# A change to a kernel

A Trainium2 kernel in raw Bass for eight cores. Each change is traced through the code before it is run; then its result is given, and at the end why.

## The inputs

From the reference program:

~~~python
D_MODEL = 1024
BATCH = 1
SEQ = 512
DEPTH = 1
MEM_LEN = 256
N_BRANCH = 3
CONV_WIDTH = D_MODEL // 2
CONV_TAPS = 3
SSM_WIDTH = D_MODEL // 2
SSM_GROUP = 16
SSM_GROUPS = SSM_WIDTH // SSM_GROUP
SSM_STATE = 64
XATTN_HEADS = 4
XATTN_HEAD_DIM = 128
XATTN_WIDTH = XATTN_HEADS * XATTN_HEAD_DIM
D_FF = 4 * D_MODEL
GATE_COLS = N_BRANCH * D_MODEL
IN_COLS = GATE_COLS + 3 * CONV_WIDTH + SSM_WIDTH + XATTN_WIDTH
ALPHA = (2.0 * DEPTH) ** 0.25
BETA = (8.0 * DEPTH) ** -0.25
LN_EPS = 1e-5
DT_MIN = 1e-3
DT_MAX = 1e-1
kernel_name = "hybrid_gated_conv_s5_xattn_deepnorm"
~~~

The reference program's inputs, by name, type and shape, before any split over the cores:

~~~text
x: float32 [1, 512, 1024]
mem: float32 [1, 256, 1024]
w_in: float32 [1, 1024, 5632]
b_gate: float32 [1, 3072]
conv_w: float32 [1, 3, 512]
w_conv_out: float32 [1, 512, 1024]
ssm_lam_re: float32 [1, 32, 64]
ssm_lam_im: float32 [1, 32, 64]
ssm_log_dt: float32 [1, 32]
ssm_b_re: float32 [1, 32, 64, 16]
ssm_b_im: float32 [1, 32, 64, 16]
ssm_c_re: float32 [1, 32, 16, 64]
ssm_c_im: float32 [1, 32, 16, 64]
ssm_d: float32 [1, 512]
w_glu: float32 [1, 512, 2048]
w_kv: float32 [1, 1024, 1024]
w_xattn_out: float32 [1, 512, 1024]
w_out: float32 [1, 1024, 1024]
ln1_g: float32 [1, 1024]
ln1_b: float32 [1, 1024]
w_up: float32 [1, 1024, 4096]
b_up: float32 [1, 4096]
w_down: float32 [1, 4096, 1024]
b_down: float32 [1, 1024]
ln2_g: float32 [1, 1024]
ln2_b: float32 [1, 1024]
~~~

## The kernel

This version passes the check below. Parts that the changes do not touch are left out, as marked.

~~~python
import math
from collections import namedtuple
from contextlib import ExitStack
import numpy as np
import concourse.bass as bass
from concourse import mybir
F32 = mybir.dt.float32
F32R = mybir.dt.float32r
I32 = mybir.dt.int32
ALU = mybir.AluOpType
ACT = mybir.ActivationFunctionType
AX = mybir.AxisListType
CORES = 8
P = 128
S, D, M = 512, 1024, 256
OWN = S // CORES
PREFIX = S - OWN
HALF = D // 2
KD = D // P
CW = D // 2
CB = CW // P
HEADS = CB
MT = M // P
GCH, NST = 16, 64
PAIRS = CW // GCH // 2
BP = PAIRS // CB
CHUNK = P
CHUNKS = S // CHUNK
LAST0 = 3 * CHUNK
OWN0 = PREFIX
D_FF = 4 * D
FP = D_FF // D
ALPHA = 2.0 ** 0.25
EPS = 1e-5
SCALE = float(P) ** -0.5
GATE_COLS = 3 * D
CONV_COL, U_COL, Q_COL = GATE_COLS, GATE_COLS + 3 * CW, GATE_COLS + 4 * CW
UNIT = 2048
SLOTS = 10
PARTS = [("x0", 1), ("u0", 1), ("x1", 1), ("u1", 1), ("ch", 4), ("g0", 4), ("g1", 4), ("bq", 4), ("mem", 1), ("kv", 4),
         ("g2", 4), ("conv", 2), ("xo", 2), ("glub", 2), ("glua", 2), ("out", 4), ("up", 4 * FP), ("down", 4 * FP)]
FIRST = {}
N_UNITS = 0
# ... lines 44 to 46 left out
U_ROOM, MEM_ROOM, KV_ROOM = SLOTS, SLOTS + 1, SLOTS + 3
ROOMS = {FIRST["glub"]: U_ROOM, FIRST["glua"]: MEM_ROOM, FIRST["glua"] + 1: MEM_ROOM + 1, FIRST["up"] + 4: KV_ROOM}
N_PLACES = SLOTS + len(ROOMS)
PLACE = []
_turns = list(range(SLOTS))
for _n in range(N_UNITS):
    PLACE.append(ROOMS[_n] if _n in ROOMS else _turns.pop(0))
    _turns.append(PLACE[-1])
HALF_UNIT = UNIT // 2
SPLIT_BUFS = 3
SPLIT_UNITS = [FIRST["u1"]] + [FIRST["ch"] + i for i in range(4)] + [FIRST["kv"] + i for i in range(4)]
N_DVE_HALVES = 2 * 5
BU_AT = 4
DIRECT = [n for n in range(N_UNITS) if n not in SPLIT_UNITS + [FIRST["x0"], FIRST["x1"], FIRST["mem"]]]
def used(n):
    return DIRECT.index(n) + 1
def half_of(name, kt):
    if name == "u1":
        return kt // 2
    return 2 * SPLIT_UNITS.index(FIRST[name]) + kt
LAM_RE, LAM_IM, LOG_DT = 0, PAIRS, 2 * PAIRS
B_RE = 3 * PAIRS
B_IM = B_RE + PAIRS * GCH
D_SKIP = B_IM + PAIRS * GCH
TAPS = D_SKIP + CB
B_UP = TAPS + 3 * CB
IDENT = B_UP + D_FF // P
STEPS = IDENT + P
N_PARAMS = STEPS + CHUNK
B_DOWN, LN_ROWS = 6, 8
BIAS_ROWS = 16
UNREAD = {ACT.Exp: 41, ACT.Gelu_apprx_tanh: 42, ACT.Sigmoid: 43, ACT.Sqrt: 44}
MAGIC = 1.5 * 2.0 ** 23
LOG2E = 1.0 / math.log(2.0)
LN2_HI, LN2_LO = 0.693359375, math.log(2.0) - 0.693359375
TWO_PI_1 = 6.28125
TWO_PI_2 = round((2 * math.pi - TWO_PI_1) * 2 ** 19) / 2.0 ** 19
TWO_PI_3 = 2 * math.pi - TWO_PI_1 - TWO_PI_2
ANGLE_MAX = 1.0e5
TURN = 2 * 3.1415925
DT, MAG, ANG, TURNS, T1, T2, T3, T4, KR, KI, RDEN, A128R, A128I, A64R, A64I = range(15)
SIN, COS = range(2)
SEMAPHORES = """
    rates_in params_in c_in bias_in
    unit_used half_used hi_ready lo_ready kv_lo u0_hi u0_lo x_hi x_lo xo_ready mem_hi mem_lo
    u_out k_out k_T kT_out v_out bt_done bt_out uo_T uo_out e_done e_out m_done m_read acc_used
    c_out cz_ready cz_T conv_read z_ready bq_out bq_T bqT_out bu_done bu_read
    gates_out scores_done neg_max exps_done probs_ready probs_T pT_out o_done o_out
    states_ready y_done y_ready ys_ready gb_out merged m_T mT_out
    gain_done gain_out ln_stats ln_mixed var_ready sd_ready x1_ready x1_T x1T_out
    hpre_ready h_T relu_act h_ready result_ready
    angles sines bd_ready powers_ready mag_ready zeros_ready quarter_ready alpha_ready mixers_ready c_ready
    dve_chain pool_chain
""".split()
def build(nc, xu_in, xT_in, mem_in, units_in, params_in, c_in, bias_in, out):
    with ExitStack() as stack:
        def sbuf(name, *dims, dt=F32):
            return stack.enter_context(nc.sbuf_tensor(name, [P, *dims], dt))
        def two_turns(first, then, n):
            with nc.sbuf_tensor(first, [P, n], F32R) as parts:
                pass
            return parts, sbuf(then, n)
        def part(region, at, *dims):
            n = int(np.prod(dims))
            flat = region[:, at:at + n]
            if len(dims) == 1:
                return flat
            names = "abcd"[:len(dims)]
            return flat.rearrange(f"p ({' '.join(names)}) -> p {' '.join(names)}", **dict(zip(names[1:], dims[1:])))
        KS = KD // 2
        W1 = PAIRS * (OWN + 1)
        N_DECAYS = 4 * W1
        ring = sbuf("ring", SLOTS, UNIT)
# ... lines 120 to 129 left out
        bd_room = sbuf("bd_room", 2 * PAIRS * 2 * GCH)
# ... lines 131 to 140 left out
        ps = stack.enter_context(nc.psum_tensor("ps", [P, 8, 512], F32))
        xh, xl = (part(x_parts, i * KS * S, KS, S) for i in range(2))
        x3h, x3l = (part(x_parts, 2 * KS * S + i * KS * P, KS, P) for i in range(2))
        E = [part(x_room, c * PAIRS * CHUNK, PAIRS, CHUNK) for c in range(2)]
# ... lines 145 to 148 left out
        x0h, x0l = (part(x0_parts, i * KS // 2 * S, KS // 2, S) for i in range(2))
# ... lines 150 to 152 left out
        u0_parts = w_hi[SPLIT_BUFS - 1], w_lo[SPLIT_BUFS - 1]
# ... lines 154 to 160 left out
        C = part(split_room, next(late), 2, PAIRS, 2 * GCH)
# ... lines 162 to 166 left out
        places = [ring[:, i, :] for i in range(SLOTS)] + [u_room[:]]
# ... lines 168 to 178 left out
        BT = part(bu_room, 0, 2, CB, P)
        b_tmp = part(bu_room, 0, 4, PAIRS, GCH)
        uOwn = part(uo_room, 0, CW)
        cy = part(uo_room, 0, 2, CB, OWN)
        c_rows, cz_rows = (part(bu_room, 2 * CB * P + i * CW, CW) for i in range(2))
        ident, steps = (params[:, c:c + P] for c in (IDENT, STEPS))
        avg, diff = mixers[:, 0, :], mixers[:, 1, :]
        nmax, rmax, rsum, rinv = (small[:, 2 * i:2 * i + 2] for i in range(4))
        bn6, mv, mix = small[:, 8:14], small[:, 14:16], small[:, 16:19]
        ve, sd, ry, rt = (small[:, 20 + i:21 + i] for i in range(4))
        eps = small[:, 24:26]
        quarter = small[:, 26:28]
        s = namedtuple("Semaphores", SEMAPHORES)(*[stack.enter_context(nc.semaphore(n)) for n in SEMAPHORES])
        def several(name, n):
            return [stack.enter_context(nc.semaphore(f"{name}{i}")) for i in range(n)]
        unit_in, first_in = several("unit_in", N_PLACES), several("first_in", 2)
        last_in, out_in = several("last_in", 5), several("out_in", 2)
        U_BANK, C_BANK, H_BANK, CZ_BANK, UO_BANK, BT_BANK = 0, 4, 5, 4, 0, (0, 1)
        E_BANK, M_BANK, BU_BANK, B_BANK, Q_BANK, BQT_BANK = (0, 1), (2, 4), 2, 6, 7, 0
        K_BANK, V_BANK, KT_BANK, S_BANK, PT_BANK, O_BANK = (1, 6), (7, 0), (1, 7), 0, 7, 0
        GATE_BANK, YA_BANK, Y_BANK, YC_BANK, GA_BANK, GB_BANK = (6, 5, 5), 2, 3, 4, 5, 1
        MT_BANK, OUT_BANK, GAIN_BANK, LN_BANK, X1T_BANK = 7, 6, (0, 3, 4, 0), (7, 1), 5
        UP_BANK, HT_BANK, DOWN_BANK = (0, 1, 3, 6), ((7, 5), (4, 0)), 2
        def bank(i):
            return ps[:, i, :]
        def states_of(first, n):
            return ps[:, first:first + 2, :].rearrange("p a n -> p (a n)").rearrange("p (q n) -> p q n", n=n)[:, 0:PAIRS, :]
        def bu_of(c):
            return ps[:, BU_BANK:BU_BANK + BP, c * CB * OWN:(c + 1) * CB * OWN].rearrange("p a (b t) -> p b a t", t=OWN)
        def by_pair(a):
            return a.rearrange("p (b a) t -> p b a t", a=BP)
        def raw_half(n, i):
            return places[PLACE[n]][:, i * HALF_UNIT:(i + 1) * HALF_UNIT]
        def first_x(i):
            return places[i][:, 0:HALF_UNIT].rearrange("p (t n) -> p t n", n=S)
        def first_w(i):
            return places[i][:, HALF_UNIT:UNIT]
        def first_x_cols(cols):
            return ring[:, 0:2, 0:HALF_UNIT].rearrange("p a (t n) -> p a t n", n=S)[:, :, :, cols]
        def by_load(a):
            return a.rearrange("p (a t) n -> p a t n", a=2)
        def raw_kts(n, cols):
            return places[PLACE[n]].rearrange("p (t n) -> p t n", n=cols)
        def landed(engine, n):
            if n in (FIRST["x0"], FIRST["u0"]):
                engine.wait_ge(first_in[0], 16)
                engine.wait_ge(first_in[1], 16)
            else:
                engine.wait_ge(unit_in[PLACE[n]], 16 * PLACE[2:n + 1].count(PLACE[n]))
        block = stack.enter_context(nc.Block())
        @block.tensor
        def _(pe):
            def unit(n):
                landed(pe, n)
                return places[PLACE[n]]
            def transpose(dst, src):
                return pe.transpose(dst, src, ident)
            def own_x(kt):
                return xo[:, kt, :]
            def mm3(dst, lhs, rhs, start, stop):
                pe.matmul(dst, lhs[0], rhs[0], start=start, stop=False)
                pe.matmul(dst, lhs[0], rhs[1], start=False, stop=False)
                return pe.matmul(dst, lhs[1], rhs[0], start=False, stop=stop)
            def split_half(i):
                if i < N_DVE_HALVES:
                    pe.wait_ge(s.lo_ready, i + 1)
                else:
                    pe.wait_ge(s.kv_lo, i - N_DVE_HALVES + 1)
                return w_hi[i % SPLIT_BUFS], w_lo[i % SPLIT_BUFS]
            def cut(parts, at):
                return [a[:, at] for a in parts]
            def halves(b, rows, w, start, stop):
                for h in range(2):
                    last = pe.matmul(ps[h * OWN:(h + 1) * OWN, b, :], rows, w[:, h * HALF:(h + 1) * HALF], start=start, stop=stop)
                return last
            def add_rows(b, row, start, stop):
                for h in range(2):
                    last = pe.matmul(ps[h * OWN:(h + 1) * OWN, b, :], ident[:, row + h:row + h + 1].broadcast_to([P, OWN]), biases[:],
                                     start=start, stop=stop)
                return last
            def stream(name, b, rows, kts, first=0, bias=None, start=True, end=True):
                if bias is not None:
                    add_rows(b, bias, True, False)
                for kt in range(kts):
                    n = FIRST[name] + first + kt // 2
                    if n == N_UNITS - 1 and kt % 2:
                        for i in range(2):
                            pe.wait_ge(last_in[3 + i], 16)
                            cols = slice(i * HALF // 2, (i + 1) * HALF // 2)
                            w = raw_half(n, 1)[:, i * HALF:(i + 1) * HALF]
                            for h in range(2):
                                last = pe.matmul(ps[h * OWN:(h + 1) * OWN, b, cols], rows(kt), w[:, h * HALF // 2:(h + 1) * HALF // 2],
                                                 start=False, stop=i == 1)
                        last.then_inc(s.unit_used, 1)
                        return last
                    if n >= N_UNITS - 2:
                        pe.wait_ge(last_in[kt - kts + 4], 16)
                        w = raw_half(n, kt % 2)
                    else:
                        w = unit(n)[:, (kt % 2) * D:(kt % 2 + 1) * D]
                    last = halves(b, rows(kt), w, kt == 0 and start and bias is None, kt == kts - 1 and end)
                    if kt % 2:
                        last.then_inc(s.unit_used, 1)
                return last
            pe.wait_ge(first_in[0], 16)
            for kt in range(KS // 2):
                x_rows = first_x(0)[:, kt, :]
                w = first_w(0)[:, kt * CW:(kt + 1) * CW]
                for a in range(CHUNKS):
                    pe.matmul(bank(U_BANK + a), x_rows[:, a * P:(a + 1) * P], w, start=kt == 0, stop=False)
            pe.wait_ge(s.x_lo, 1)
            pe.wait_ge(s.u0_lo, 1)
            for kt in range(KS // 2):
                for a in range(CHUNKS):
                    last = mm3(bank(U_BANK + a), (x0h[:, kt, a * P:(a + 1) * P], x0l[:, kt, a * P:(a + 1) * P]),
                               cut(u0_parts, slice(kt * CW, (kt + 1) * CW)), False, False)
            last.then_inc(s.unit_used, 1)
            for kt in range(KS):
                if kt % 2 == 0:
                    pe.wait_ge(s.x_lo, kt // 2 + 2)
                    w = split_half(half_of("u1", kt))
                for a in range(CHUNKS):
                    last = mm3(bank(U_BANK + a), (xh[:, kt, a * P:(a + 1) * P], xl[:, kt, a * P:(a + 1) * P]),
                               cut(w, slice(kt % 2 * CW, (kt % 2 + 1) * CW)), False, kt == KS - 1)
                if kt % 2:
                    last.then_inc(s.half_used, 1)
            pe.wait_ge(s.x_lo, 4)
            for kt in range(KD):
                w = split_half(half_of("ch", kt))
                rows = (x3h[:, kt, :], x3l[:, kt, :]) if kt < KS else (xh[:, kt - KS, LAST0:], xl[:, kt - KS, LAST0:])
                for i, b in enumerate((C_BANK, H_BANK)):
                    last = mm3(bank(b), rows, cut(w, slice(i * CW, (i + 1) * CW)), kt == 0, kt == KD - 1)
                last.then_inc(s.half_used, 1)
            pe.wait_ge(s.xo_ready, 2)
            pe.wait_ge(s.bias_in, 16)
            stream("g0", GATE_BANK[0], own_x, KD, bias=0)
            pe.wait_ge(s.cz_ready, 1)
            for b in range(CB):
# ... lines 317 to 342 left out
            last.then_inc(s.m_done, 1)
            pe.wait_ge(s.bd_ready, 6)
            for c in range(2):
                for b in range(CB):
                    last = transpose(ps[:, BT_BANK[c], b * P:(b + 1) * P], Bd[:, c, b * BP:(b + 1) * BP].rearrange("p q g c -> p (q g c)"))
                last.then_inc(s.bt_done, 1)
            for kt in range(KD):
# ... lines 350 to 355 left out
                if kt % 2:
                    last.then_inc(s.unit_used, 1)
            pe.wait_ge(s.bq_out, 2)
            pe.wait_ge(s.bt_out, 2)
            for i in range(4):
                last = transpose(ps[:, BQT_BANK, i * P:(i + 1) * P], bq_rows[:, i * P:(i + 1) * P])
            last.then_inc(s.bq_T, 1)
            pe.wait_ge(s.mem_lo, 2)
            pe.wait_ge(s.bqT_out, 1)
            for kt in range(KD):
                w = split_half(half_of("kv", kt))
                rows = (mem_h[:, kt, :], mem_l[:, kt, :])
                for mt in range(MT):
                    for i, b in enumerate((K_BANK, V_BANK)):
                        last = mm3(bank(b[mt]), cut(rows, slice(mt * P, (mt + 1) * P)), cut(w, slice(i * CW, (i + 1) * CW)),
                                   kt == 0, kt == KD - 1)
                last.then_inc(s.half_used, 1)
                if kt == BU_AT:
                    pe.wait_ge(s.m_read, CHUNKS - 1)
# ... lines 375 to 406 left out
            pe.wait_ge(s.c_ready, 4)
            def read_out(first, end):
                for q in range(first, end):
                    b, at = divmod(q, BP)
                    dst = ps[at * 2 * GCH:(at + 1) * 2 * GCH, Y_BANK, b * OWN:(b + 1) * OWN]
                    pe.matmul(dst, C[:, 0, q, :], state_r[:, q, :], start=True, stop=False)
                    last = pe.matmul(dst, C[:, 1, q, :], state_i[:, q, :], start=False, stop=True)
                return last
# ... lines 415 to 429 left out
            def gain_rows(i):
                add_rows(GAIN_BANK[i], LN_ROWS + 2 * i, True, True).then_inc(s.gain_done, 1)
            for i in range(2):
                gain_rows(i)
# ... lines 434 to 440 left out
            def tile_of(rows, kt):
                h, nb = divmod(kt, 4)
                return rows[:, nb * P + h * OWN:nb * P + (h + 1) * OWN]
# ... lines 444 to 449 left out
            def mix_stats(n):
                pe.wait_ge(s.mixers_ready, 3)
                pe.matmul(ps[:, LN_BANK[n], 0:2], avg, eps, start=True, stop=False)
                pe.wait_ge(s.ln_stats, n + 1)
                pe.matmul(ps[:, LN_BANK[n], 0:2], avg, mv, start=False, stop=True)
                pe.matmul(ps[:, LN_BANK[n], 2:3], diff, mv[:, 0:1], start=True, stop=True).then_inc(s.ln_mixed, 1)
            mix_stats(0)
            pe.wait_ge(s.gain_out, 1)
# ... lines 458 to 465 left out
            def turn_up(p):
                pe.wait_ge(s.hpre_ready, p + 1)
                if p >= 2:
                    pe.wait_ge(s.h_ready, p - 1)
                for i in range(4):
                    last = transpose(ps[:, HT_BANK[p % 2][i // 2], (i % 2) * P:(i % 2 + 1) * P], hpre[:, p % 2, i * P:(i + 1) * P])
                last.then_inc(s.h_T, 1)
            def up(p):
                stream("up", UP_BANK[p], lambda kt: tile_of(x1T, kt), KD, first=4 * p)
            def down(p):
                pe.wait_ge(s.h_ready, p + 1)
                return stream("down", DOWN_BANK, lambda kt: tile_of(hT[:, p], kt), KD, first=4 * p, start=False, end=p == FP - 1)
# ... lines 478 to 487 left out
        def _(sp):
            def freed(n):
                if n in DIRECT:
                    sp.wait_ge(s.unit_used, used(n))
                if n in SPLIT_UNITS:
                    i = 2 * (SPLIT_UNITS.index(n) + 1)
                    sp.wait_ge(s.lo_ready if i <= N_DVE_HALVES else s.kv_lo, i if i <= N_DVE_HALVES else i - N_DVE_HALVES)
                if n in (FIRST["x0"], FIRST["u0"]):
                    sp.wait_ge(s.unit_used, used(FIRST["u0"]))
                if n in (FIRST["x0"], FIRST["u0"], FIRST["x1"]):
                    sp.wait_ge(s.xo_ready, 2)
                    sp.wait_ge(s.x_lo, 4)
                if n == FIRST["mem"]:
                    sp.wait_ge(s.mem_lo, 2)
            for i in range(2):
                sp.dma_start(places[i], xu_in[i]).then_inc(first_in[i], 16)
            sp.dma_start(params[:, :B_RE], params_in[:, :B_RE]).then_inc(s.rates_in, 16)
            streamed = 0
            for n in range(2, N_UNITS):
                before = [i for i in range(n) if PLACE[i] == PLACE[n]]
                if before:
                    freed(before[-1])
                elif PLACE[n] == U_ROOM:
                    sp.wait_ge(s.acc_used, 1)
                elif PLACE[n] in (MEM_ROOM, MEM_ROOM + 1):
                    sp.wait_ge(s.half_used, 2 * len(SPLIT_UNITS))
                elif PLACE[n] == KV_ROOM:
                    sp.wait_ge(s.o_done, 1)
                if n == FIRST["x1"]:
                    src = xT_in
# ... lines 518 to 522 left out
                if n >= N_UNITS - 2:
                    cuts = (0, D, 2 * D) if n == N_UNITS - 2 else (0, D, D + HALF, 2 * D)
                    for i in range(len(cuts) - 1):
                        at = slice(cuts[i], cuts[i + 1])
                        sp.dma_start(places[PLACE[n]][:, at], src[:, at]).then_inc(last_in[i + 2 * (n - N_UNITS + 2)], 16)
                else:
                    sp.dma_start(places[PLACE[n]], src).then_inc(unit_in[PLACE[n]], 16)
                if n == FIRST["u1"]:
                    sp.dma_start(params[:, B_RE:], params_in[:, B_RE:]).then_inc(s.params_in, 16)
            for i in range(2):
                sp.wait_ge(s.result_ready, i + 1)
                half = slice(i * HALF // 2, (i + 1) * HALF // 2)
                sp.dma_start(out[:, half], res[:, half]).then_inc(out_in[i], 16)
            for i in range(2):
                sp.wait_ge(out_in[i], 16)
        @block.gpsimd
        def _(pool):
            links = [0]
            def link(ins):
                ins.then_inc(s.pool_chain, 1)
                links[0] += 1
                pool.wait_ge(s.pool_chain, links[0])
            pool.memset(quarter[:, SIN:SIN + 1], 0.0).then_inc(s.quarter_ready, 1)
            pool.memset(quarter[:, COS:COS + 1], TURN / 4).then_inc(s.quarter_ready, 1)
            pool.memset(biases[:], 0.0).then_inc(s.zeros_ready, 1)
            pool.memset(bd_room[:], 0.0).then_inc(s.bd_ready, 1)
            pool.wait_ge(s.bd_ready, 1)
            pool.memset(u[OWN:P, CHUNKS - 1, :], 0.0).then_inc(s.bd_ready, 1)
            pool.wait_ge(s.bd_ready, 2)
            pool.wait_ge(s.u0_hi, 1)
            pool.tensor_tensor(u0_parts[1], first_w(1), u0_parts[0].bitcast(F32), ALU.subtract).then_inc(s.u0_lo, 1)
            landed(pool, FIRST["x0"])
            pool.tensor_copy(by_load(xo[:, 0:KS, :]), first_x_cols(slice(OWN0, S))).then_inc(s.xo_ready, 1)
            landed(pool, FIRST["x1"])
            pool.tensor_copy(xo[:, KS:KD, :], raw_kts(FIRST["x1"], S)[:, :, OWN0:]).then_inc(s.xo_ready, 1)
            pool.wait_ge(s.params_in, 16)
            pool.tensor_scalar(alpha_I[:], ident, ALPHA, None, ALU.mult).then_inc(s.alpha_ready, 1)
            pool.wait_ge(s.m_done, 1)
            link(pool.tensor_copy(mags, sm[:, MAG, :].unsqueeze(2).broadcast_to([P, PAIRS, OWN + 1])))
            pool.memset(mags[:, :, 0:1], 0.0).then_inc(s.mag_ready, 1)
            pool.wait_ge(s.half_used, 2 * len(SPLIT_UNITS))
            link(pool.memset(C, 0.0))
            pool.wait_ge(s.c_in, 16)
            for c in range(2):
                for g in range(2):
                    h = slice(g * NST, (g + 1) * NST)
                    pool.tensor_copy(C[h, c, :, g * GCH:(g + 1) * GCH], c_in_rows[h, c]).then_inc(s.c_ready, 1)
            pool.wait_ge(s.c_ready, 4)
            for h in range(2):
                link(pool.tensor_tensor(avg[:, h * OWN:(h + 1) * OWN], ident[:, 0:OWN], ident[:, OWN:P], ALU.add))
            link(pool.tensor_scalar(avg, avg, 0.5, None, ALU.mult))
            pool.tensor_tensor(diff, ident, avg, ALU.subtract).then_inc(s.mixers_ready, 1)
            pool.memset(eps[:, 0:1], 0.0).then_inc(s.mixers_ready, 1)
            pool.memset(eps[:, 1:2], EPS).then_inc(s.mixers_ready, 1)
        @block.scalar
        def _(act):
            act.wait_ge(s.zeros_ready, 1)
            act.dma_start(biases[0:BIAS_ROWS], bias_in).then_inc(s.bias_in, 16)
            def copy(dst, src, done):
                act.activation(dst, src, ACT.Copy).then_inc(done, 1)
            def load_table(func):
                unread = UNREAD[func]
                act.activation(small[:, unread:unread + 1], ident[:, 0:1], func)
            def split_hi(first, end):
                for i in range(first, end):
                    n = SPLIT_UNITS[i // 2]
                    if i % 2 == 0:
                        landed(act, n)
                    if i >= SPLIT_BUFS:
                        act.wait_ge(s.half_used, i - SPLIT_BUFS + 1)
                    copy(w_hi[i % SPLIT_BUFS], raw_half(n, i % 2), s.hi_ready)
            act.wait_ge(first_in[1], 16)
            copy(x0h, first_x(1), s.x_hi)
            copy(u0_parts[0], first_w(1), s.u0_hi)
            landed(act, FIRST["x1"])
            for i in range(2):
                copy(xh[:, 2 * i:2 * i + 2, :], raw_kts(FIRST["x1"], S)[:, 2 * i:2 * i + 2, :], s.x_hi)
                if i == 0:
                    split_hi(0, 1)
            split_hi(1, 2)
            copy(by_load(x3h), first_x_cols(slice(LAST0, S)), s.x_hi)
            act.wait_ge(s.unit_used, used(FIRST["u0"]))
            split_hi(2, N_DVE_HALVES)
            act.wait_ge(s.half_used, half_of("u1", KS - 1) + 1)
            act.wait_ge(s.bd_ready, 2)
            for a in range(CHUNKS - 1):
                copy(u[:, a, :], bank(U_BANK + a), s.u_out)
            copy(u[0:OWN, CHUNKS - 1, :], ps[0:OWN, U_BANK + CHUNKS - 1, :], s.u_out)
            copy(uOwn[OWN:P, :], ps[OWN:P, U_BANK + CHUNKS - 1, :], s.u_out)
            act.wait_ge(s.half_used, half_of("ch", KD - 1) + 1)
            copy(c_rows, bank(C_BANK), s.c_out)
            act.wait_ge(s.quarter_ready, 2)
# ... lines 615 to 618 left out
            def gate(g):
                act.wait_ge(s.unit_used, used(FIRST[f"g{g}"] + 3))
                act.activation(sg[g], bank(GATE_BANK[g]), ACT.Sigmoid).then_inc(s.gates_out, 1)
            gate(0)
# ... lines 623 to 627 left out
            for c in range(2):
                act.wait_ge(s.bt_done, c + 1)
                copy(BT[:, c].rearrange("p b n -> p (b n)"), bank(BT_BANK[c]), s.bt_out)
            act.wait_ge(s.unit_used, used(FIRST["bq"] + 3))
            copy(bq_rows[:, 0:CW // 2], ps[:, B_BANK, 0:CW // 2], s.bq_out)
            copy(bq_rows[:, CW // 2:CW], ps[:, Q_BANK, 0:CW // 2], s.bq_out)
# ... lines 634 to 637 left out
            split_hi(N_DVE_HALVES + SPLIT_BUFS, 2 * len(SPLIT_UNITS))
            act.wait_ge(s.half_used, 2 * len(SPLIT_UNITS))
            act.dma_start(c_in_rows, c_in).then_inc(s.c_in, 16)
            for mt in range(MT):
# ... lines 642 to 661 left out
            load_table(ACT.Sigmoid)
            act.wait_ge(s.unit_used, used(FIRST["glub"] + 1))
            act.activation(sg[3], bank(GB_BANK), ACT.Sigmoid).then_inc(s.gb_out, 1)
            def gain_copy(i):
                act.wait_ge(s.gain_done, i + 1)
                copy(gains[:, i, :], bank(GAIN_BANK[i]), s.gain_out)
# ... lines 668 to 673 left out
            def sqrt_var(n):
                act.wait_ge(s.var_ready, n + 1)
                act.activation(sd, ve, ACT.Sqrt).then_inc(s.sd_ready, 1)
# ... lines 677 to 680 left out
            def copy_up(p):
                act.wait_ge(s.unit_used, used(FIRST["up"] + 4 * p + 3))
                if p >= 2:
                    act.wait_ge(s.h_T, p - 1)
                copy(hpre[:, p % 2, :], bank(UP_BANK[p]), s.hpre_ready)
            def relu_up(p):
                act.wait_ge(s.h_T, p + 1)
                if p:
                    act.wait_ge(s.h_ready, p)
                for nb in range(2):
                    for h in range(2):
                        at = nb * P + h * OWN
                        c = B_UP + p * KD + 4 * h + nb
                        act.activation(relu[:, at:at + OWN], ps[:, HT_BANK[p % 2][0], at:at + OWN], ACT.Relu,
                                       bias=params[:, c:c + 1]).then_inc(s.relu_act, 1)
# ... lines 696 to 702 left out
        def _(dve):
            links = [0]
            def link(ins):
                ins.then_inc(s.dve_chain, 1)
                links[0] += 1
                dve.wait_ge(s.dve_chain, links[0])
            def tt(dst, a, b, op):
                link(dve.tensor_tensor(dst, a, b, op))
            def sv(i):
                return sm[:, i, :]
            def vexp(dst, src):
                c, n, r, bits = sv(T1), sv(T2), sv(T3), smi[:]
                link(dve.tensor_scalar(c, src, -104.0, 89.0, ALU.max, ALU.min))
                link(dve.tensor_scalar(n, c, LOG2E, MAGIC, ALU.mult, ALU.add))
                link(dve.tensor_scalar(n, n, MAGIC, None, ALU.subtract))
                link(dve.scalar_tensor_tensor(r, n, -LN2_HI, c, ALU.mult, ALU.add))
                link(dve.scalar_tensor_tensor(r, n, -LN2_LO, r, ALU.mult, ALU.add))
                link(dve.tensor_scalar(n, n, -127.0, 128.0, ALU.max, ALU.min))
                link(dve.tensor_scalar(bits, n, 127.0, None, ALU.add))
                link(dve.tensor_scalar(bits, bits, 23, None, ALU.logical_shift_left))
                link(dve.tensor_scalar(c, r, 1.0 / math.factorial(7), None, ALU.mult))
                for k in (6, 5, 4, 3, 2, 1):
                    link(dve.scalar_tensor_tensor(c, c, 1.0 / math.factorial(k), r, ALU.add, ALU.mult))
                link(dve.scalar_tensor_tensor(dst, c, 1.0, bits.bitcast(F32), ALU.add, ALU.mult))
            lr, li, ld = (params[:, c:c + PAIRS] for c in (LAM_RE, LAM_IM, LOG_DT))
            dve.wait_ge(s.x_hi, 1)
            dve.tensor_tensor(x0l, first_x(1), x0h.bitcast(F32), ALU.subtract).then_inc(s.x_lo, 1)
            dve.wait_ge(s.rates_in, 16)
            vexp(sv(DT), ld)
            tt(sv(ANG), li, sv(DT), ALU.mult)
            link(dve.tensor_scalar(sv(ANG), sv(ANG), -ANGLE_MAX, ANGLE_MAX, ALU.max, ALU.min))
            link(dve.tensor_scalar(sv(T1), sv(ANG), 1.0 / (2 * math.pi), MAGIC, ALU.mult, ALU.add))
            link(dve.tensor_scalar(sv(T1), sv(T1), MAGIC, None, ALU.subtract))
            for piece in (TWO_PI_1, TWO_PI_2, TWO_PI_3):
                link(dve.scalar_tensor_tensor(sv(ANG), sv(T1), -piece, sv(ANG), ALU.mult, ALU.add))
            link(dve.tensor_scalar(sv(TURNS), sv(ANG), 1.0 / (2 * math.pi), None, ALU.mult))
            def split_lo(first, end, done=s.lo_ready):
                for i in range(first, end):
                    dve.wait_ge(s.hi_ready, i + 1)
                    dve.tensor_tensor(w_lo[i % SPLIT_BUFS], raw_half(SPLIT_UNITS[i // 2], i % 2), w_hi[i % SPLIT_BUFS].bitcast(F32),
                                      ALU.subtract).then_inc(done, 1)
            def split_kv(first, end):
                split_lo(N_DVE_HALVES + first, N_DVE_HALVES + end, s.kv_lo)
            for i in range(2):
                dve.wait_ge(s.x_hi, i + 2)
                dve.tensor_tensor(xl[:, 2 * i:2 * i + 2, :], raw_kts(FIRST["x1"], S)[:, 2 * i:2 * i + 2, :],
                                  xh[:, 2 * i:2 * i + 2, :].bitcast(F32), ALU.subtract).then_inc(s.x_lo, 1)
                split_lo(i, i + 1)
            dve.wait_ge(s.x_hi, 4)
            dve.tensor_tensor(by_load(x3l), first_x_cols(slice(LAST0, S)), by_load(x3h.bitcast(F32)), ALU.subtract).then_inc(s.x_lo, 1)
            dve.wait_ge(s.params_in, 16)
            table = [P, PAIRS, CHUNK]
            each_step = steps.unsqueeze(1).broadcast_to(table)
            tt(angle[SIN], each_step, sv(TURNS).unsqueeze(2).broadcast_to(table), ALU.mult)
            link(dve.tensor_scalar(angle[COS], angle[SIN], MAGIC, MAGIC, ALU.add, ALU.subtract))
            split_lo(2, 3)
            dve.tensor_tensor(angle[SIN], angle[SIN], angle[COS], ALU.subtract).then_inc(s.angles, 1)
            dve.wait_ge(s.angles, 1)
            dve.scalar_tensor_tensor(angle[COS], angle[SIN], -1.0, angle[SIN], ALU.mult, ALU.max).then_inc(s.angles, 1)
# ... lines 762 to 808 left out
            tt(bi, a2, a3, ALU.add)
            dve.wait_ge(s.bd_ready, 2)
            for c, src in enumerate((br, bi)):
                for g in range(2):
                    h = slice(g * NST, (g + 1) * NST)
                    dve.tensor_copy(Bd[h, c, :, g, :], src[h]).then_inc(s.bd_ready, 1)
            a64 = [a[:, :, OWN] for a in pw]
            link(dve.tensor_copy(sv(A64R), a64[0]))
# ... lines 817 to 827 left out
            def split_mem():
                landed(dve, FIRST["mem"])
                dve.wait_ge(s.half_used, half_of("ch", KD - 1) + 1)
                for i in range(2):
                    at = slice(i * KS, (i + 1) * KS)
                    dve.tensor_copy(mem_h[:, at, :], raw_kts(FIRST["mem"], M)[:, at, :]).then_inc(s.mem_hi, 1)
                for i in range(2):
                    dve.wait_ge(s.mem_hi, i + 1)
                    at = slice(i * KS, (i + 1) * KS)
                    dve.tensor_tensor(mem_l[:, at, :], raw_kts(FIRST["mem"], M)[:, at, :], mem_h[:, at, :].bitcast(F32),
                                      ALU.subtract).then_inc(s.mem_lo, 1)
            dve.wait_ge(s.m_done, 1)
            mr, mi = (states_of(M_BANK[c], CHUNKS * GCH).rearrange("p q (a c) -> p q a c", c=GCH) for c in range(2))
# ... lines 841 to 864 left out
            link(dve.tensor_reduce(turn_r[:, :, 0:1], a2, axis=AX.X, op=ALU.add))
            dve.tensor_reduce(turn_i[:, :, 0:1], a4, axis=AX.X, op=ALU.add).then_inc(s.acc_used, 1)
            split_kv(5, 2 * KS)
            dve.wait_ge(s.bu_done, 1)
# ... lines 869 to 882 left out
            def flat(a):
                return a.rearrange("p q t -> p (q t)")
# ... lines 885 to 892 left out
            dve.tensor_tensor(state_r, state_r, tmp64, ALU.subtract)
            dve.scalar_tensor_tensor(state_i, ti, -1.0, tr, ALU.mult, ALU.subtract).then_inc(s.states_ready, 1)
            dve.wait_ge(s.scores_done, 1)
            link(dve.tensor_reduce(rmax, bank(S_BANK).rearrange("p (a m) -> p a m", m=M), axis=AX.X, op=ALU.max))
# ... lines 897 to 905 left out
            m0, m1, m2 = (mm[:, i, :] for i in range(3))
            dve.wait_ge(s.unit_used, used(FIRST["conv"] + 1))
            dve.wait_ge(s.gates_out, 3)
            dve.wait_ge(s.y_done, 1)
            tt(m0, bank(YA_BANK), sg[0], ALU.mult)
            dve.wait_ge(s.unit_used, used(FIRST["xo"] + 1))
            tt(m1, bank(YC_BANK), sg[2], ALU.mult)
            tt(m0, m0, m1, ALU.add)
            dve.wait_ge(s.gb_out, 1)
            tt(m1, sg[1], sg[3], ALU.mult)
            dve.wait_ge(s.unit_used, used(FIRST["glua"] + 1))
            tt(m2, bank(GA_BANK), m1, ALU.mult)
            dve.tensor_tensor(m0, m0, m2, ALU.add).then_inc(s.merged, 1)
            def norm(n, row, gain, dst, done, pieces):
# ... lines 920 to 931 left out
                for i in range(pieces):
                    at = slice(i * HALF // pieces, (i + 1) * HALF // pieces)
                    dve.scalar_tensor_tensor(dst[:, at], dst[:, at], ry, gains[:, gain + 1, at], ALU.mult, ALU.add).then_inc(done, 1)
            dve.wait_ge(s.unit_used, used(FIRST["out"] + 3))
            dve.wait_ge(s.gain_out, 2)
            norm(0, bank(OUT_BANK), 0, x1, s.x1_ready, 2)
            for p in range(FP):
# ... lines 939 to 948 left out
                dve.tensor_tensor(hT[:, p, :], relu, relu, ALU.mult).then_inc(s.h_ready, 1)
            dve.wait_ge(s.unit_used, used(N_UNITS - 1))
            norm(1, bank(DOWN_BANK), 2, res, s.result_ready, 2)
def layout(x, mem, w_in, b_gate, conv_w, w_conv_out, ssm_lam_re, ssm_lam_im, ssm_log_dt, ssm_b_re, ssm_b_im, ssm_c_re,
           ssm_c_im, ssm_d, w_glu, w_kv, w_xattn_out, w_out, ln1_g, ln1_b, w_up, b_up, w_down, b_down, ln2_g, ln2_b):
    def k_units(w, per, cols):
        return w.reshape(-1, per, P, cols).transpose(0, 2, 1, 3).reshape(-1, P, UNIT)
    win = w_in[0]
# ... lines 957 to 964 left out
    def states(a):
        return a.reshape(PAIRS, 2, NST, -1).transpose(1, 2, 0, 3).reshape(P, -1)
    log_dt = np.broadcast_to(ssm_log_dt[0].reshape(2 * PAIRS, 1), (2 * PAIRS, NST))
    ssm = np.concatenate([states(a) for a in (ssm_lam_re[0], ssm_lam_im[0], log_dt, ssm_b_re[0], ssm_b_im[0])], axis=1)
    c_rows = np.stack([w[0].reshape(PAIRS, 2, GCH, NST).transpose(1, 3, 0, 2) for w in (ssm_c_re, ssm_c_im)], axis=2)
    vec = np.concatenate([ssm_d[0].reshape(CB, P).T, conv_w[0].reshape(3 * CB, P).T, b_up[0].reshape(D_FF // P, P).T], axis=1)
    params = np.concatenate([ssm, vec, np.eye(P), np.tile(np.arange(CHUNK), (P, 1))], axis=1).astype(np.float32)
    bias = np.concatenate([a[0].reshape(-1, HALF) for a in (b_gate, b_down, ln1_g, ln1_b, ln2_g, ln2_b)])
    shared = dict(mem=mem[0].T.reshape(KD, P, M).transpose(1, 0, 2).reshape(P, UNIT), units=units[1:], params=params,
                  c=c_rows.reshape(P, 2, PAIRS, GCH), bias=bias)
    shared = {k: np.ascontiguousarray(a) for k, a in shared.items()}
    first = units[0]
    padded = np.concatenate([np.zeros((PREFIX, D), np.float32), x[0]])
    own = []
    for core in range(CORES):
        window = padded[core * OWN:core * OWN + S]
        window = np.concatenate([window[i:min(i + CHUNK, PREFIX)][::-1] for i in range(0, PREFIX, CHUNK)] + [window[PREFIX:S]])
        xT = window.T.reshape(2, KD // 2, P, S).transpose(0, 2, 1, 3).reshape(2, P, 2, HALF_UNIT)
        xu = np.concatenate([xT[0].transpose(1, 0, 2), first.reshape(P, 2, HALF_UNIT).transpose(1, 0, 2)], axis=2)
        own.append(dict(xu=np.ascontiguousarray(xu), xT=np.ascontiguousarray(xT[1].reshape(P, UNIT))))
    return shared, own
def program(nc, shapes):
    aps = {f"{name}_in": nc.dram_tensor(f"in_{name}", list(shape), F32, kind="ExternalInput").ap() for name, shape in shapes.items()}
    out = nc.dram_tensor("out", [P, HALF], F32, kind="ExternalOutput").ap()
    build(nc, **aps, out=out)
def kernel(x, mem, w_in, b_gate, conv_w, w_conv_out, ssm_lam_re, ssm_lam_im, ssm_log_dt, ssm_b_re, ssm_b_im,
           ssm_c_re, ssm_c_im, ssm_d, w_glu, w_kv, w_xattn_out, w_out, ln1_g, ln1_b, w_up, b_up, w_down, b_down,
           ln2_g, ln2_b):
    import concourse.bacc as bacc
    from concourse.bass_utils import run_bass_kernel_spmd
    given = (x, mem, w_in, b_gate, conv_w, w_conv_out, ssm_lam_re, ssm_lam_im, ssm_log_dt, ssm_b_re, ssm_b_im, ssm_c_re,
             ssm_c_im, ssm_d, w_glu, w_kv, w_xattn_out, w_out, ln1_g, ln1_b, w_up, b_up, w_down, b_down, ln2_g, ln2_b)
    shared, own = layout(*(np.asarray(a) for a in given))
    nc = bacc.Bacc("TRN2", target_bir_lowering=False, num_devices=1)
    program(nc, {name: a.shape for name, a in {**shared, **own[0]}.items()})
    maps = [{f"in_{name}": a for name, a in {**shared, **mine}.items()} for mine in own]
    result = run_bass_kernel_spmd(nc, maps, core_ids=list(range(CORES)))
# ... lines 1002 to 1004 left out
~~~

## The check

Each version is built for the chip and then run in the instruction-level simulator with its race detector on. The run must end, and the outputs must be finite and agree with the reference within bounds. A version can fail by a data race, a semaphore race, a deadlock, NaN or inf, wrong values, a read of memory that it has not written, or a refusal by the build. The simulator fills memory that was never written with NaN and refuses most reads of bytes that still belong to an earlier tile.

## Change 1, to the kernel above

~~~diff
--- before.py
+++ after.py
@@ -57,6 +57,7 @@
 SPLIT_UNITS = [FIRST["u1"]] + [FIRST["ch"] + i for i in range(4)] + [FIRST["kv"] + i for i in range(4)]
 N_DVE_HALVES = 2 * 5
 BU_AT = 4
+WARM = 3
 DIRECT = [n for n in range(N_UNITS) if n not in SPLIT_UNITS + [FIRST["x0"], FIRST["x1"], FIRST["mem"]]]
 def used(n):
     return DIRECT.index(n) + 1
@@ -88,7 +89,7 @@
 SIN, COS = range(2)
 SEMAPHORES = """
     rates_in params_in c_in bias_in
-    unit_used half_used hi_ready lo_ready kv_lo u0_hi u0_lo x_hi x_lo xo_ready mem_hi mem_lo
+    unit_used half_used hi_ready lo_ready kv_lo first_hi first_lo x_hi x_lo xo_ready mem_hi mem_lo
     u_out k_out k_T kT_out v_out bt_done bt_out uo_T uo_out e_done e_out m_done m_read acc_used
     c_out cz_ready cz_T conv_read z_ready bq_out bq_T bqT_out bu_done bu_read
     gates_out scores_done neg_max exps_done probs_ready probs_T pT_out o_done o_out
@@ -191,8 +192,9 @@
         s = namedtuple("Semaphores", SEMAPHORES)(*[stack.enter_context(nc.semaphore(n)) for n in SEMAPHORES])
         def several(name, n):
             return [stack.enter_context(nc.semaphore(f"{name}{i}")) for i in range(n)]
-        unit_in, first_in = several("unit_in", N_PLACES), several("first_in", 2)
+        unit_in, first_in = several("unit_in", N_PLACES), several("first_in", 4)
         last_in, out_in = several("last_in", 5), several("out_in", 2)
+        WARM_BANK = 7
         U_BANK, C_BANK, H_BANK, CZ_BANK, UO_BANK, BT_BANK = 0, 4, 5, 4, 0, (0, 1)
         E_BANK, M_BANK, BU_BANK, B_BANK, Q_BANK, BQT_BANK = (0, 1), (2, 4), 2, 6, 7, 0
         K_BANK, V_BANK, KT_BANK, S_BANK, PT_BANK, O_BANK = (1, 6), (7, 0), (1, 7), 0, 7, 0
@@ -209,20 +211,20 @@
             return a.rearrange("p (b a) t -> p b a t", a=BP)
         def raw_half(n, i):
             return places[PLACE[n]][:, i * HALF_UNIT:(i + 1) * HALF_UNIT]
-        def first_x(i):
-            return places[i][:, 0:HALF_UNIT].rearrange("p (t n) -> p t n", n=S)
-        def first_w(i):
-            return places[i][:, HALF_UNIT:UNIT]
+        def first_x(kt):
+            return raw_half(kt // 2, kt % 2)[:, 0:S]
+        def first_w(kt):
+            return raw_half(kt // 2, kt % 2)[:, S:S + CW]
         def first_x_cols(cols):
-            return ring[:, 0:2, 0:HALF_UNIT].rearrange("p a (t n) -> p a t n", n=S)[:, :, :, cols]
+            return ring[:, 0:2, :].rearrange("p a (t n) -> p a t n", t=2)[:, :, :, cols]
         def by_load(a):
             return a.rearrange("p (a t) n -> p a t n", a=2)
         def raw_kts(n, cols):
             return places[PLACE[n]].rearrange("p (t n) -> p t n", n=cols)
         def landed(engine, n):
             if n in (FIRST["x0"], FIRST["u0"]):
-                engine.wait_ge(first_in[0], 16)
-                engine.wait_ge(first_in[1], 16)
+                for kt in range(KS):
+                    engine.wait_ge(first_in[kt], 16)
             else:
                 engine.wait_ge(unit_in[PLACE[n]], 16 * PLACE[2:n + 1].count(PLACE[n]))
         block = stack.enter_context(nc.Block())
@@ -280,29 +282,30 @@
                     if kt % 2:
                         last.then_inc(s.unit_used, 1)
                 return last
-            pe.wait_ge(first_in[0], 16)
+            pe.wait_ge(s.bd_ready, 1)
+            for i in range(WARM):
+                pe.matmul(ps[:, WARM_BANK, 0:2 * P], bd_room[:, 0:P], bd_room[:, 0:2 * P], start=True, stop=True)
             for kt in range(KS // 2):
-                x_rows = first_x(0)[:, kt, :]
-                w = first_w(0)[:, kt * CW:(kt + 1) * CW]
+                pe.wait_ge(first_in[kt], 16)
+                x_rows, w = first_x(kt), first_w(kt)
                 for a in range(CHUNKS):
                     pe.matmul(bank(U_BANK + a), x_rows[:, a * P:(a + 1) * P], w, start=kt == 0, stop=False)
-            pe.wait_ge(s.x_lo, 1)
-            pe.wait_ge(s.u0_lo, 1)
             for kt in range(KS // 2):
+                pe.wait_ge(s.first_lo, 2 * kt + 2)
                 for a in range(CHUNKS):
                     last = mm3(bank(U_BANK + a), (x0h[:, kt, a * P:(a + 1) * P], x0l[:, kt, a * P:(a + 1) * P]),
                                cut(u0_parts, slice(kt * CW, (kt + 1) * CW)), False, False)
             last.then_inc(s.unit_used, 1)
             for kt in range(KS):
                 if kt % 2 == 0:
-                    pe.wait_ge(s.x_lo, kt // 2 + 2)
+                    pe.wait_ge(s.x_lo, kt // 2 + 1)
                     w = split_half(half_of("u1", kt))
                 for a in range(CHUNKS):
                     last = mm3(bank(U_BANK + a), (xh[:, kt, a * P:(a + 1) * P], xl[:, kt, a * P:(a + 1) * P]),
                                cut(w, slice(kt % 2 * CW, (kt % 2 + 1) * CW)), False, kt == KS - 1)
                 if kt % 2:
                     last.then_inc(s.half_used, 1)
-            pe.wait_ge(s.x_lo, 4)
+            pe.wait_ge(s.x_lo, 3)
             for kt in range(KD):
                 w = split_half(half_of("ch", kt))
                 rows = (x3h[:, kt, :], x3l[:, kt, :]) if kt < KS else (xh[:, kt - KS, LAST0:], xl[:, kt - KS, LAST0:])
@@ -496,11 +499,11 @@
                     sp.wait_ge(s.unit_used, used(FIRST["u0"]))
                 if n in (FIRST["x0"], FIRST["u0"], FIRST["x1"]):
                     sp.wait_ge(s.xo_ready, 2)
-                    sp.wait_ge(s.x_lo, 4)
+                    sp.wait_ge(s.x_lo, 3)
                 if n == FIRST["mem"]:
                     sp.wait_ge(s.mem_lo, 2)
-            for i in range(2):
-                sp.dma_start(places[i], xu_in[i]).then_inc(first_in[i], 16)
+            for kt in range(KS):
+                sp.dma_start(raw_half(kt // 2, kt % 2), xu_in[kt]).then_inc(first_in[kt], 16)
             sp.dma_start(params[:, :B_RE], params_in[:, :B_RE]).then_inc(s.rates_in, 16)
             streamed = 0
             for n in range(2, N_UNITS):
@@ -542,15 +545,13 @@
                 ins.then_inc(s.pool_chain, 1)
                 links[0] += 1
                 pool.wait_ge(s.pool_chain, links[0])
+            pool.memset(bd_room[:], 0.0).then_inc(s.bd_ready, 1)
             pool.memset(quarter[:, SIN:SIN + 1], 0.0).then_inc(s.quarter_ready, 1)
             pool.memset(quarter[:, COS:COS + 1], TURN / 4).then_inc(s.quarter_ready, 1)
             pool.memset(biases[:], 0.0).then_inc(s.zeros_ready, 1)
-            pool.memset(bd_room[:], 0.0).then_inc(s.bd_ready, 1)
-            pool.wait_ge(s.bd_ready, 1)
+            pool.wait_ge(s.zeros_ready, 1)
             pool.memset(u[OWN:P, CHUNKS - 1, :], 0.0).then_inc(s.bd_ready, 1)
             pool.wait_ge(s.bd_ready, 2)
-            pool.wait_ge(s.u0_hi, 1)
-            pool.tensor_tensor(u0_parts[1], first_w(1), u0_parts[0].bitcast(F32), ALU.subtract).then_inc(s.u0_lo, 1)
             landed(pool, FIRST["x0"])
             pool.tensor_copy(by_load(xo[:, 0:KS, :]), first_x_cols(slice(OWN0, S))).then_inc(s.xo_ready, 1)
             landed(pool, FIRST["x1"])
@@ -591,9 +592,10 @@
                     if i >= SPLIT_BUFS:
                         act.wait_ge(s.half_used, i - SPLIT_BUFS + 1)
                     copy(w_hi[i % SPLIT_BUFS], raw_half(n, i % 2), s.hi_ready)
-            act.wait_ge(first_in[1], 16)
-            copy(x0h, first_x(1), s.x_hi)
-            copy(u0_parts[0], first_w(1), s.u0_hi)
+            for kt in range(KS // 2):
+                act.wait_ge(first_in[KS // 2 + kt], 16)
+                copy(x0h[:, kt, :], first_x(KS // 2 + kt), s.first_hi)
+                copy(u0_parts[0][:, kt * CW:(kt + 1) * CW], first_w(KS // 2 + kt), s.first_hi)
             landed(act, FIRST["x1"])
             for i in range(2):
                 copy(xh[:, 2 * i:2 * i + 2, :], raw_kts(FIRST["x1"], S)[:, 2 * i:2 * i + 2, :], s.x_hi)
@@ -725,8 +727,13 @@
                     link(dve.scalar_tensor_tensor(c, c, 1.0 / math.factorial(k), r, ALU.add, ALU.mult))
                 link(dve.scalar_tensor_tensor(dst, c, 1.0, bits.bitcast(F32), ALU.add, ALU.mult))
             lr, li, ld = (params[:, c:c + PAIRS] for c in (LAM_RE, LAM_IM, LOG_DT))
-            dve.wait_ge(s.x_hi, 1)
-            dve.tensor_tensor(x0l, first_x(1), x0h.bitcast(F32), ALU.subtract).then_inc(s.x_lo, 1)
+            for kt in range(KS // 2):
+                dve.wait_ge(s.first_hi, 2 * kt + 1)
+                dve.tensor_tensor(x0l[:, kt, :], first_x(KS // 2 + kt), x0h[:, kt, :].bitcast(F32), ALU.subtract).then_inc(s.first_lo, 1)
+                dve.wait_ge(s.first_hi, 2 * kt + 2)
+                cols = slice(kt * CW, (kt + 1) * CW)
+                dve.tensor_tensor(u0_parts[1][:, cols], first_w(KS // 2 + kt), u0_parts[0][:, cols].bitcast(F32),
+                                  ALU.subtract).then_inc(s.first_lo, 1)
             dve.wait_ge(s.rates_in, 16)
             vexp(sv(DT), ld)
             tt(sv(ANG), li, sv(DT), ALU.mult)
@@ -744,11 +751,11 @@
             def split_kv(first, end):
                 split_lo(N_DVE_HALVES + first, N_DVE_HALVES + end, s.kv_lo)
             for i in range(2):
-                dve.wait_ge(s.x_hi, i + 2)
+                dve.wait_ge(s.x_hi, i + 1)
                 dve.tensor_tensor(xl[:, 2 * i:2 * i + 2, :], raw_kts(FIRST["x1"], S)[:, 2 * i:2 * i + 2, :],
                                   xh[:, 2 * i:2 * i + 2, :].bitcast(F32), ALU.subtract).then_inc(s.x_lo, 1)
                 split_lo(i, i + 1)
-            dve.wait_ge(s.x_hi, 4)
+            dve.wait_ge(s.x_hi, 3)
             dve.tensor_tensor(by_load(x3l), first_x_cols(slice(LAST0, S)), by_load(x3h.bitcast(F32)), ALU.subtract).then_inc(s.x_lo, 1)
             dve.wait_ge(s.params_in, 16)
             table = [P, PAIRS, CHUNK]
@@ -979,9 +986,9 @@
     for core in range(CORES):
         window = padded[core * OWN:core * OWN + S]
         window = np.concatenate([window[i:min(i + CHUNK, PREFIX)][::-1] for i in range(0, PREFIX, CHUNK)] + [window[PREFIX:S]])
-        xT = window.T.reshape(2, KD // 2, P, S).transpose(0, 2, 1, 3).reshape(2, P, 2, HALF_UNIT)
-        xu = np.concatenate([xT[0].transpose(1, 0, 2), first.reshape(P, 2, HALF_UNIT).transpose(1, 0, 2)], axis=2)
-        own.append(dict(xu=np.ascontiguousarray(xu), xT=np.ascontiguousarray(xT[1].reshape(P, UNIT))))
+        xT = window.T.reshape(2, KD // 2, P, S)
+        xu = np.concatenate([xT[0], first.reshape(P, KD // 2, CW).transpose(1, 0, 2)], axis=2)
+        own.append(dict(xu=np.ascontiguousarray(xu), xT=np.ascontiguousarray(xT[1].transpose(1, 0, 2).reshape(P, UNIT))))
     return shared, own
 def program(nc, shapes):
     aps = {f"{name}_in": nc.dram_tensor(f"in_{name}", list(shape), F32, kind="ExternalInput").ap() for name, shape in shapes.items()}
~~~

### Trace

1. The diff, in order.
- `WARM = 3` is added. The semaphores `u0_hi`, `u0_lo` become `first_hi`, `first_lo`. `first_in` grows from 2 to 4, and `WARM_BANK = 7` appears.
- `first_x`, `first_w` and `first_x_cols` index ring slots 0 and 1 by k-tile. `landed` waits on four semaphores for x0/u0.
- PE: three warm matmuls on `bd_room`, per-k-tile waits, `first_lo` waits, and `x_lo` thresholds one lower.
- SP: four half-slot loads, and `freed` waits `x_lo` 3.
- Pool: the `bd_room` memset moves first, a `zeros_ready` wait replaces the `bd_ready` 1 wait, and the `u0_parts[1]` subtraction goes.
- ACT: four first copies. DVE: four first subtractions, and `x_hi` thresholds one lower.
- `layout`: `xu` becomes four k-tile blocks, and `xT` is formed differently.

2. Do the host bytes match the new views? `window.T` is [1024, 512], reshaped to (2, 4, 128, 512). `xT[0]` is (4, 128, 512), indexed kt, partition, time. `first` is (128, 2048) with kt-major columns; reshaped to (128, 4, 512) and transposed it is (4, 128, 512). Joining on axis 2 gives (4, 128, 1024). Block 3 goes to `raw_half(1, 1)`, slot 1 columns 1024 to 2047, where `first_x(3)` reads the first 512 and `first_w(3)` the next 512. `xT[1]` transposed to (128, 4, 512) and flattened gives p, kt, time, which is the previous order. The dram shape comes from the array, so `xu_in[kt]` is [128, 1024]. Values agree.

3. `first_x_cols`: `ring[:, 0:2, :]` with t=2 gives n=1024, and columns 448:512 or 384:512 lie inside the x part of each half. The four (slot, half) pairs are kt 0 to 3, matching `by_load`'s (a t) split of 4 k-tiles. The shapes are [128, 2, 2, 64] for `xo` and [128, 2, 2, 128] for `x3h`, equal on both sides.

4. Does every first-load reader wait for its bytes?
- PE kt=0 waits `first_in[0]`, kt=1 waits `first_in[1]`. ACT kt=0 waits `first_in[2]`, kt=1 waits `first_in[3]`.
- Each semaphore has a single DMA of 16, so only full completion meets a wait.
- DVE reads `first_x(2+kt)` and `first_w(2+kt)` after `first_hi`, raised by ACT copies that followed those landings.
- Pool waits all four through `landed`. ACT's x3h copy reads k-tiles 0 and 1 as well. Among its own printed waits in front are `first_in[2]`, `first_in[3]` and `unit_in` for x1. Are blocks 0 and 1 known to have landed there?

5. That needs following. The Trainium skill, in "DMA: Bandwidth & Descriptors", states that completion is not FIFO per issuing engine, so `first_in[3]` says nothing of block 0. Before x3h, ACT runs `landed(act, FIRST["x1"])`, xh i=0, `split_hi(0, 1)`, xh i=1 and `split_hi(1, 2)`. `split_hi` calls `landed(act, u1)` at i=0, and it has no `half_used` wait for i below 3. None of these names `first_in[0]` or `first_in[1]`. The wait `unit_used >= used(u0)` comes after the x3h copy. Could an indirect chain supply the landing?
- x1 and u1 occupy places 2 and 3, which nothing held earlier, so `before` is empty and SP issues them without any wait on the first loads.
- ACT's other printed early wait is `zeros_ready`, raised by the Pool memset of `biases`, which precedes Pool's `landed`.
- No chain reaches block 0 or 1.

6. Was this covered before the change? The old ACT waited only `first_in[1]` and then read `ring[:, 0:2]` in the same x3h copy, so slot 0 was equally unnamed by ACT. The printed old code therefore has the same missing direct wait, and it passed. The new version reads blocks 0, 1, 2 and 3 with waits on 2 and 3: the exposure concerns the same two k-tiles, which formerly sat in slot 0. The diff does not enlarge it in kind. In time, the copy still follows x1 and u1 landings, which are issued after all four first loads, now split into transfers of 512 KiB instead of 1 MiB. The DVE x3l read follows the same ACT copy and has no `first_in[0]` wait either, so it shares the exposure. Whether the checker orders same-queue DMAs cannot be settled from the lines; the earlier pass is evidence that this pattern is accepted, not proof that it is sound on silicon.

7. Counts. `first_hi` is raised to 1, 2, 3, 4 by ACT in x, w, x, w order. DVE waits 1, 2 for kt=0 and 3, 4 for kt=1. `first_lo` reaches 2 and 4, and PE waits 2 and 4. `x_hi` now gets 3 increments, with DVE waits 1, 2, 3. `x_lo` gets 3, with PE waits 1, 2 in u1 and 3 before ch, and SP waits 3. No threshold exceeds its total. No printed line uses the old names.

8. Cycle? PE's first wait is on Pool's first instruction, which waits for nothing. ACT waits `zeros_ready`, then loads. DVE needs ACT, PE needs DVE. ACT's `unit_used` wait needs PE's first group, which needs only `bd_ready` 1, `first_in[0]`, `first_in[1]` and `first_lo` 4. It ends.

9. Warm matmuls. `bd_room` has 2*16*2*16 = 1024 F32 columns; 128 stationary and 256 moving are legal, and the output takes 1 KiB of bank 7. The memset has raised `bd_ready` before the read, so no NaN. Bank 7 has no printed use before later groups, all on PE, and U uses banks 0 to 3. Among the later writers of those SBUF bytes are DVE's Bd copies, which wait only `bd_ready` 2. Are the PE reads finished by then? DVE passed `split_lo(2, 3)`, needing `hi_ready` 3; ACT gave that after `unit_used` 1, raised by a PE matmul behind the warm ones. The skill's "TensorE: Matmul & The Clock Gate" has matmuls complete in program order. Ordered.

10. Can the `u` memset meet PE's `bd_ready` 1 early? Between it and the `bd_room` memset stands the wait on the `biases` memset. Every Q7 core takes its share of each instruction in turn, and an instruction completes when all eight are done ("GPSIMD Engine Reference"), so `zeros_ready` 1 implies `bd_room` is done. The increments come in order.

11. Reuse. `u0_parts` is `w_hi[2]`, `w_lo[2]`. ACT rewrites `w_hi[2]` after `unit_used`, DVE rewrites `w_lo[2]` after `hi_ready` 3. Slots 0 and 1 are refilled after `unit_used`, `xo_ready` 2 and `x_lo` 3; DVE's first subtractions precede x3l on its queue. Removing Pool's `u0_hi` wait strands nothing, since Pool no longer touches those bytes.

12. Weighing: data layout, counts and reuse close. The riskiest new access is the warm read of `bd_room`, closed by `pe.wait_ge(s.bd_ready, 1)` in front and `act.wait_ge(s.unit_used, used(FIRST["u0"]))` behind. The remaining doubt is the indirect landing of k-tiles 0 and 1 for x3h, present in the same form earlier. A pass is forecast, with a data race as the alternative.

Verdict before the run: it passes the check (chance of passing: 83 in 100).

### Result

The version passed the check. It also gave the right result on a Trainium2 chip.

## Why change 1 passed

A near version failed with a data race:

~~~text
RaceCondition: Serialization hazard (Pool instruction with Q7 core 4 writing SBUF partitions 64-79 then Pool instruction with Q7 core 0 writing SBUF partitions 64-79): the earlier instruction is Pool instruction #8 and engine Pool is only synchronized with Pool instructions through #5 when the current instruction issues; two Q7 cores both reading, or both writing, the same 16 SBUF partitions at the same time can corrupt data and hang the Pool engine (seen on trn2 hardware). Make the Pool engine wait for the earlier instruction's completion before it issues the current one.
Earlier instruction:
[cut]
~~~

From that version to this one:

~~~diff
--- before.py
+++ after.py
@@ -550,5 +550,5 @@
             pool.memset(quarter[:, COS:COS + 1], TURN / 4).then_inc(s.quarter_ready, 1)
             pool.memset(biases[:], 0.0).then_inc(s.zeros_ready, 1)
-            pool.wait_ge(s.bd_ready, 1)
+            pool.wait_ge(s.zeros_ready, 1)
             pool.memset(u[OWN:P, CHUNKS - 1, :], 0.0).then_inc(s.bd_ready, 1)
             pool.wait_ge(s.bd_ready, 2)
~~~

The easiest place to break was Pool's start. The change moves `pool.memset(bd_room[:], 0.0)` to the front, so the instruction just before the `u` memset is now `pool.memset(biases[:], 0.0)`. That memset starts at partition 0, so core 4 writes partitions 64-79. The memset of `u[OWN:P, CHUNKS - 1, :]` starts at partition 64, so there core 0 writes the same 16 partitions, at other bytes. The GPSIMD page says that a Q7 core starts the next instruction once its own share is done. The rule that decides the case comes from the message: two cores must not write the same 16 partitions at once, so Pool must wait for the earlier completion.

`pool.wait_ge(s.zeros_ready, 1)` supplies that wait, and because each core works in order it covers the three earlier memsets too. The near version kept `pool.wait_ge(s.bd_ready, 1)`, which now proves only the first memset. The message fits: synchronized through #5 (likely `bd_room`), while #8 (likely `biases`, after the two `quarter` memsets) is open. In the kernel before the change the `bd_room` memset came last, so the same `bd_ready` wait covered all four. After the `u` memset, `pool.wait_ge(s.bd_ready, 2)` closes the opposite pair, before the `xo` copy that starts at partition 0.

The trace in hindsight. The forecast was right. Step 5 is false where it says that `first_in[3]` says nothing of block 0 and that no chain reaches block 0 or 1. The DMA page denies completion order when the later DMA uses fewer of the 16 DMA engines. These loads cover 128 partitions each, so each runs on all 16, and an engine's semaphore increment lands only after every earlier write from that engine. The full 16 on `first_in[3]` therefore also covers blocks 0 and 1, which SP issued earlier on the same queue. Step 10 came closest to the deciding pair: it noted the wait on the `biases` memset but used it only to order the `bd_ready` increments, never asking about different cores on partitions 64-79. Step 12 then named the warm read of `bd_room` as the riskiest access and missed this pair.

Steps 2, 3, 7, 8 and 9 agree with the run. The doubt of steps 5 and 6, ACT reading blocks 0 and 1 without a wait on `first_in[0]` or `first_in[1]`, raised no report and the chip result was right, which agrees with that rule. Step 6 leaned there on the earlier pass, where the rule itself was available.

To carry over. When Pool instructions are reordered around an existing wait, check that, for any Pool instruction behind it, the wait still covers the last earlier Pool instruction in which a different core works on the same 16 partitions, both reading or both writing, even where the buffers are disjoint.
